# A change to a kernel

A Trainium2 kernel in Tile. Each change is traced through the code before it is run; then its result is given, and at the end why.

## The inputs

From the reference program:

~~~python
D_MODEL = 1024
BATCH = 1
SEQ = 1024
DEPTH = 1
POOL_WIDTH = D_MODEL // 2
POOL_GROUPS = 4
POOL_GROUP_DIM = POOL_WIDTH // POOL_GROUPS
POOL_WINDOWS = (2, 4, 8, 16)
ATTN_WIDTH = D_MODEL - POOL_WIDTH
N_DIFF_HEADS = 4
DIFF_HEAD_DIM = ATTN_WIDTH // (2 * N_DIFF_HEADS)
DIFF_V_DIM = 2 * DIFF_HEAD_DIM
IN_PROJ_WIDTH = POOL_WIDTH + 3 * ATTN_WIDTH
Q_BLOCK = 128
NUM_BUCKETS = 32
MAX_DISTANCE = 128
D_FF = 2816
CONV_WIDTH = 3
NORM_EPS = 1e-6
SUBLN_EPS = 1e-5
NEG_INF = -1e30
kernel_name = "hybrid_pool_diffattn_convffn"
_drawn_inputs = setup_inputs
def setup_inputs(seed: int = 0) -> dict:
    key = jax.random.key(seed)
    ks = jax.random.split(key, 20)
    f32 = jnp.float32
    nrm = lambda k, shape, s: jax.random.normal(k, shape, f32) * s
    return {
        "x": jax.random.normal(ks[0], (BATCH, SEQ, D_MODEL), f32),
        "norm_mix_g": 1.0 + nrm(ks[1], (DEPTH, D_MODEL), 0.02),
        "w_in": nrm(ks[2], (DEPTH, D_MODEL, IN_PROJ_WIDTH), D_MODEL ** -0.5),
        "pool_w": nrm(ks[3], (DEPTH, POOL_GROUPS, POOL_GROUP_DIM, POOL_GROUP_DIM), POOL_GROUP_DIM ** -0.5),
        "pool_scale": 1.0 + nrm(ks[4], (DEPTH, POOL_WIDTH), 0.1),
        "lambda_q1": nrm(ks[5], (DEPTH, DIFF_HEAD_DIM), 0.1),
        "lambda_k1": nrm(ks[6], (DEPTH, DIFF_HEAD_DIM), 0.1),
        "lambda_q2": nrm(ks[7], (DEPTH, DIFF_HEAD_DIM), 0.1),
        "lambda_k2": nrm(ks[8], (DEPTH, DIFF_HEAD_DIM), 0.1),
        "subln_g": 1.0 + nrm(ks[9], (DEPTH, DIFF_V_DIM), 0.02),
        "rel_bias": nrm(ks[10], (NUM_BUCKETS, N_DIFF_HEADS), 0.5),
        "w_out": nrm(ks[11], (DEPTH, D_MODEL, D_MODEL), D_MODEL ** -0.5),
        "norm_ffn_g": 1.0 + nrm(ks[12], (DEPTH, D_MODEL), 0.02),
        "ffn_w_in": nrm(ks[13], (DEPTH, D_MODEL, 2 * D_FF), D_MODEL ** -0.5),
        "ffn_conv_w": nrm(ks[14], (DEPTH, CONV_WIDTH, D_FF), CONV_WIDTH ** -0.5),
        "ffn_conv_b": nrm(ks[15], (DEPTH, D_FF), 0.01),
        "ffn_w_out": nrm(ks[16], (DEPTH, D_FF, D_MODEL), D_FF ** -0.5),
        "norm_final_g": 1.0 + nrm(ks[17], (D_MODEL,), 0.02),
    }
def setup_inputs(seed=0):
    import zlib
    import numpy as np
    out = dict(_drawn_inputs(seed))
    spreads = {}
    factors = {'lambda_q1': 60.075,
     'lambda_k2': 3.1,
     'subln_g': 5.376,
     'norm_ffn_g': 4.739,
     'ffn_conv_b': 26.335,
     'norm_final_g': 8.257}
    for name, (base, spread) in spreads.items():
        noise = np.random.default_rng([zlib.crc32(name.encode()), seed]).standard_normal(out[name].shape)
        drawn = base * np.exp(spread * noise) if base else spread * noise
        out[name] = __import__('jax').numpy.asarray(drawn.astype(out[name].dtype))
    for name, factor in factors.items():
        out[name] = (out[name] * factor).astype(out[name].dtype)
    return out
~~~

## The kernel

This version passes the check below.

~~~python
import math
from contextlib import ExitStack
import concourse.bass as bass
import concourse.tile as tile
from concourse import mybir
from concourse.masks import make_identity
from concourse._compat import with_exitstack
F32 = mybir.dt.float32
F32R = mybir.dt.float32r
AF = mybir.ActivationFunctionType
ALU = mybir.AluOpType
PSUM = bass.MemoryType.PSUM
P = 128
S = 1024
D = 1024
KC = D // P
NT = S // P
NH = 4
FF = 2816
NCT = FF // P
POOL_W = (2, 4, 8, 16)
EPS = 1e-6
SUB_EPS = 1e-5
LAM_INIT = 0.8 - 0.6 * math.exp(-0.3 * 0)
NEG = -1e30
TW = 384
DOWN = [3] * 6 + [4]
PRODUCTS = "1675243"
QK = 10
OUT_GROUPS = ((3, 2), (1, 0, 4), (5, 6, 7))
FIRST = ("q0", "k0", "v0")
LOADS = "x0 g x1 x2 q0 k0 s x3 v0"
SHARE = (5, 7)
PLAN = ("b0 a00 a01 q1 a02 k1 v1 a03 b1 p3 a10 q2 a11 a12 v2 a13 k2 p2 b2 a20 a21 q3 p0 a22 p1 a23 v3 k3 "
        "b3 a30 a31 a32 a33")
OUT_PLAN = "w0 x r00 r01 r02 r03 r04 r05 r06 r07 w1 r10 r11 r12 r13 r14 r15 r16 r17"
@with_exitstack
def trunk_kernel(ctx, tc, x, norm_mix_g, w_in, pool_w, rows, line, rel_bias, w_out, norm_ffn_g,
                 ffn_w_in, ffn_w_out, norm_final_g, onehot, out):
    nc = tc.nc
    x, out, w_in, w_out = x[0], out[0], w_in[0], w_out[0]
    ffn_w_in, ffn_w_out = ffn_w_in[0], ffn_w_out[0]
    scratch = nc.dram_tensor("bias_row", (NH, 512), F32).ap()
    act_d = nc.dram_tensor("act_rows", (FF, S), F32).ap()
    x1_d = nc.dram_tensor("x1_rows", (S, D), F32).ap()
    const = ctx.enter_context(tc.tile_pool(name="const", bufs=1))
    small = ctx.enter_context(tc.tile_pool(name="small", bufs=4))
    st_ws, st_slots, st_big, st_att = ExitStack(), ExitStack(), ExitStack(), ExitStack()
    slots = st_slots.enter_context(tc.tile_pool(name="slots", bufs=8))
    ws = st_ws.enter_context(tc.tile_pool(name="ws", bufs=2))
    big = st_big.enter_context(tc.tile_pool(name="big", bufs=4, side="right"))
    att = st_att.enter_context(tc.tile_pool(name="att", bufs=1))
    ps_a = ctx.enter_context(tc.tile_pool(name="ps_a", bufs=1, space=PSUM))
    def slot(dt, name):
        return slots.tile([P, S], dt, tag="y", name=name)
    def sc_ps(name):
        return ps_a.tile([P, 512], F32, tag="sc", bufs=3, name=name)
    def pv_ps(name):
        return ps_a.tile([P, 512], F32, tag="pv", bufs=1, name=name)
    def tp_ps(name):
        return ps_a.tile([P, 4, P], F32, tag="tp", bufs=2, name=name)
    def mm_ps(name):
        return ps_a.tile([P, 512], F32, tag="mm", bufs=2, name=name)
    def split(hi, lo, src, lo_eng=None):
        nc.scalar.copy(hi, src)
        (lo_eng or nc.gpsimd).tensor_tensor(lo, src, hi.bitcast(F32), op=ALU.subtract)
    def psplit(hi, lo, src):
        nc.scalar.copy(hi, src)
        nc.vector.tensor_tensor(lo, src, hi.bitcast(F32), op=ALU.subtract)
    def load_raw(src, name):
        if name in ("k0", "v0"):
            raw = slot(F32, f"raw_{name}").rearrange("p (k c) -> p k c", c=P)
        else:
            raw = ws.tile([P, KC, P], F32, tag="raw", bufs=1, name=f"raw_{name}")
        nc.sync.dma_start(raw, src)
        return raw
    def split_w(raw, name):
        if name == "v0":
            hi, lo = [slot(F32R, f"{n}_{name}").rearrange("p (k c) -> p k c", c=P) for n in ("whi", "wlo")]
        else:
            hi = ws.tile([P, KC, P], F32R, tag="whi", name=f"whi_{name}")
            lo = ws.tile([P, KC, P], F32R, tag="wlo", name=f"wlo_{name}")
        split(hi, lo, raw)
        return hi, lo
    def load_w(src, name):
        return split_w(load_raw(src, name), name)
    def newton(r, var, name):
        t = small.tile([P, 1], F32, tag="rt", name=f"rt_{name}")
        nc.vector.scalar_tensor_tensor(t, var, r, r, op0=ALU.mult, op1=ALU.mult)
        nc.vector.tensor_scalar(t, t, -0.5, 1.5, op0=ALU.mult, op1=ALU.add)
        r2 = small.tile([P, 1], F32, tag="rr", name=f"rr_{name}")
        nc.vector.tensor_tensor(r2, r, t, op=ALU.mult)
        return r2
    def row_rstd(src, sq, name):
        ss = small.tile([P, 1], F32, tag="ss", name=f"ss_{name}")
        nc.scalar.activation(sq, src, AF.Square, accum_out=ss)
        var = small.tile([P, 1], F32, tag="var", name=f"var_{name}")
        nc.vector.tensor_scalar(var, ss, 1.0 / D, EPS, op0=ALU.mult, op1=ALU.add)
        r = small.tile([P, 1], F32, tag="rs", name=f"rs_{name}")
        lg = small.tile([P, 1], F32, tag="lg", name=f"lg_{name}")
        nc.scalar.activation(lg, var, AF.Ln)
        nc.scalar.activation(r, lg, AF.Exp, scale=-0.5)
        return newton(r, var, name)
    def scale_rows(dst, src, r, g, share):
        if share:
            nc.vector.tensor_scalar(dst, src, r, None, op0=ALU.mult)
            nc.gpsimd.tensor_tensor(dst, dst, g, op=ALU.mult)
        else:
            nc.vector.scalar_tensor_tensor(dst, src, r, g, op0=ALU.mult, op1=ALU.mult)
    def to_channels(xn, hi, lo, t, name):
        for q in range(2):
            if name == "f" and q:
                tp = sc_ps(f"tp_{name}_{t}_{q}").rearrange("p (k c) -> p k c", c=P)
            else:
                tp = tp_ps(f"tp_{name}_{t}_{q}")
            for k in range(4):
                nc.tensor.transpose(tp[:, k, :], xn[:, (4 * q + k) * P:(4 * q + k + 1) * P], ident)
            psplit(hi[q][:, :, t * P:(t + 1) * P], lo[q][:, :, t * P:(t + 1) * P], tp)
    def mm3(ps, wh, wl, hh, hl, first, last):
        nc.tensor.matmul(ps, wh, hh, start=first, stop=False)
        nc.tensor.matmul(ps, wh, hl, start=False, stop=False)
        nc.tensor.matmul(ps, wl, hh, start=False, stop=last)
    nc.scalar.preload_act_table_set("natural_log_exp_and_others")
    ident = const.tile([P, P], F32, name="ident")
    make_identity(nc, ident)
    flip = const.tile([P, P], F32, name="flip")
    nc.gpsimd.memset(flip, 0.0)
    nc.gpsimd.affine_select(out=flip, in_=flip, compare_op=ALU.not_equal, fill=1.0, base=1 - P,
                            pattern=[[1, P]], channel_multiplier=1)
    ones = const.tile([P, P], F32R, name="ones")
    one_f = att.tile([P, P], F32, tag="vt", bufs=1, name="one_f")
    nc.vector.memset(one_f, 1.0)
    nc.vector.tensor_copy(ones, one_f)
    def w_in_src(c):
        return w_in[:, c * P:(c + 1) * P].rearrange("(k p) c -> p k c", p=P)
    def load_x(t):
        xt = att.tile([P, D], F32, tag="p", bufs=4, name=f"x_{t}")
        nc.sync.dma_start(xt, x[t * P:(t + 1) * P, :])
        return xt
    prow = att.tile([96, P], F32, tag="ln", bufs=3, name="prow")
    flat = att.tile([P, 276], F32, tag="ln", bufs=3, name="flat")
    lam_in = flat[:, 0:256].rearrange("p (j c) -> p j c", c=64)
    recfar = const.tile([P, 20], F32, name="recfar")
    rec_sb, far = recfar[:, 0:16], recfar[:, 16:20]
    rb = const.tile([33, NH], F32, name="rb")
    oh = att.tile([33, 512], F32, tag="ln", bufs=3, name="oh")
    def load_params():
        nc.vector.memset(rb[32:33, :], NEG)
        nc.sync.dma_start(rb[0:32, :], rel_bias)
        nc.sync.dma_start(oh, onehot)
        nc.sync.dma_start(flat, line.to_broadcast((P, 276)))
        nc.sync.dma_start(prow[0:93, :], rows)
    prm = const.tile([P, 96], F32, name="prm")
    gsub = const.tile([P, 1], F32, name="gsub")
    nlam = const.tile([P, 1], F32, name="nlam")
    def small_params():
        r_ps = sc_ps("r_ps")
        nc.tensor.matmul(r_ps[0:NH, :], rb, oh, start=True, stop=True)
        r_sb = att.tile([NH, 512], F32, tag="vt", bufs=1, name="r_sb")
        nc.vector.tensor_copy(r_sb, r_ps[0:NH, :])
        nc.sync.dma_start(scratch, r_sb)
        prm_ps = sc_ps("prm_ps")
        nc.tensor.transpose(prm_ps[:, 0:93], prow[0:93, :], ident[0:93, 0:93])
        nc.vector.tensor_copy(prm[:, 0:93], prm_ps[:, 0:93])
        nc.vector.tensor_scalar(gsub, prm[:, 92:93], 1.0 - LAM_INIT, None, op0=ALU.mult)
        nc.vector.tensor_copy(recfar, flat[:, 256:276])
        lam_s = const.tile([P, 2], F32, name="lam_s")
        lam_p = att.tile([P, 64], F32, tag="hank", bufs=1, name="lam_p")
        for j in range(2):
            nc.vector.tensor_tensor_reduce(lam_p, lam_in[:, 2 * j, :], lam_in[:, 2 * j + 1, :], 1.0, 0.0,
                                           ALU.mult, ALU.add, lam_s[:, j:j + 1])
        lam_e = const.tile([P, 2], F32, name="lam_e")
        nc.scalar.activation(lam_e, lam_s, AF.Exp)
        nc.vector.tensor_tensor(nlam, lam_e[:, 1:2], lam_e[:, 0:1], op=ALU.subtract)
        nc.vector.tensor_scalar(nlam, nlam, -LAM_INIT, None, op0=ALU.add)
    g_bc = att.tile([P, D], F32, tag="qk", bufs=QK, name="g_mix")
    hTh = [big.tile([P, 4, S], F32R, tag="h", name=f"hTh{q}") for q in range(2)]
    hTl = [big.tile([P, 4, S], F32R, tag="h", name=f"hTl{q}") for q in range(2)]
    def load_step(s):
        if s[0] == "x":
            xs[int(s[1])] = load_x(int(s[1]))
        elif s == "g":
            nc.sync.dma_start(g_bc, norm_mix_g.to_broadcast((P, D)))
        elif s == "s":
            load_params()
        else:
            first_raw[s] = load_raw(w_in_src(dict(q0=4, k0=8, v0=12)[s]), s)
    xs, first_raw, first_w, first_evac, first_ps = {}, {}, {}, {}, {}
    for s in LOADS.split():
        load_step(s)
    def first_bank(n, half):
        ps = (sc_ps if n == "v0" else mm_ps)(f"z_{n}_{half}")
        first_ps[n, half] = ps
        return ps
    def first_units(qt):
        half = qt // 2
        if half:
            if qt == 3:
                for n in FIRST:
                    proj_half(first_bank(n, 1), *first_w[n], 1)
                    with tc.high_priority():
                        first_evac[n](1, first_ps[n, 1])
            return
        for n in FIRST:
            if qt % 2 == 0:
                first_bank(n, half)
            ps = first_ps[n, half][:, (qt % 2) * 256:(qt % 2) * 256 + 256]
            wh, wl = first_w[n]
            cs = slice(qt * 256, qt * 256 + 256)
            for k in range(KC):
                mm3(ps, wh[:, k, :], wl[:, k, :], hTh[k // 4][:, k % 4, cs], hTl[k // 4][:, k % 4, cs],
                    k == 0, k == KC - 1)
            if qt % 2:
                with tc.high_priority():
                    first_evac[n](half, first_ps[n, half])
    SC = 64 ** -0.5
    def proj_half(ps, wh, wl, half):
        cs = slice(half * 512, half * 512 + 512)
        for k in range(KC):
            mm3(ps, wh[:, k, :], wl[:, k, :], hTh[k // 4][:, k % 4, cs], hTl[k // 4][:, k % 4, cs],
                k == 0, k == KC - 1)
    def inproj(c, name, evac):
        wh, wl = load_w(w_in_src(c), name)
        for half in range(2):
            ps = mm_ps(f"z_{name}_{half}")
            proj_half(ps, wh, wl, half)
            with tc.high_priority():
                evac(half, ps)
    def q_sink(h):
        q = [att.tile([P, S], F32R, tag="qk", bufs=QK, name=f"q{h}_{c}") for c in range(2)]
        def evac(half, ps):
            cs = slice(half * 512, half * 512 + 512)
            for c in range(2):
                hi = q[c][64 * c:64 * c + 64, cs]
                lo = q[c][64 - 64 * c:128 - 64 * c, cs]
                src = ps[64 * c:64 * c + 64, :]
                nc.scalar.mul(hi, src, SC)
                nc.vector.scalar_tensor_tensor(lo, src, SC, hi.bitcast(F32), op0=ALU.mult, op1=ALU.subtract)
        return q, evac
    def k_sink(h):
        kh = [(slot(F32R, f"kh{h}_{c}") if h == 1 else
               att.tile([P, S], F32R, tag="qk", bufs=QK, name=f"kh{h}_{c}")) for c in range(2)]
        kl = slot(F32R, f"kl{h}") if h == 1 else att.tile([P, S], F32R, tag="qk", bufs=QK, name=f"kl{h}")
        def evac(half, ps):
            cs = slice(half * 512, half * 512 + 512)
            for c in range(2):
                src = ps[64 * c:64 * c + 64, :]
                own = kh[c][64 * c:64 * c + 64, cs]
                nc.scalar.copy(own, src)
                nc.scalar.copy(kh[c][64 - 64 * c:128 - 64 * c, cs], src)
                nc.vector.tensor_tensor(kl[64 * c:64 * c + 64, cs], src, own.bitcast(F32), op=ALU.subtract)
        return (kh, kl), evac
    def v_sink(h):
        vh = att.tile([P, S], F32R, tag="qk", bufs=QK, name=f"vh{h}")
        if h == 1:
            vl = slot(F32R, f"vl{h}")
        else:
            vl = att.tile([P, S], F32R, tag="pl" if h == 3 else "qk", bufs=3 if h == 3 else QK, name=f"vl{h}")
        vh, vl = [a.rearrange("p (t e) -> p t e", e=P) for a in (vh, vl)]
        def evac(half, ps):
            vt = att.tile([P, 512], F32, tag="vt", bufs=1, name=f"vt{h}_{half}")
            nc.scalar.copy(vt, ps)
            tp = mm_ps(f"tpv{h}_{half}").rearrange("p (t e) -> p t e", e=P)
            for j in range(4):
                nc.tensor.transpose(tp[:, j, :], vt[:, j * P:(j + 1) * P], ident)
            psplit(vh[:, 4 * half:4 * half + 4, :], vl[:, 4 * half:4 * half + 4, :], tp)
        return (vh, vl), evac
    for t in range(NT):
        if t == 1:
            first_w.update({n: split_w(first_raw[n], n) for n in FIRST})
            q0, first_evac["q0"] = q_sink(0)
            k0, first_evac["k0"] = k_sink(0)
            v0, first_evac["v0"] = v_sink(0)
            small_params()
        if t not in xs:
            xs[t] = load_x(t)
        xt = xs[t]
        sq = att.tile([P, S], F32, tag="pl", bufs=3, name=f"sq_{t}")
        r = row_rstd(xt, sq, f"m{t}")
        scale_rows(xt, xt, r, g_bc, t in SHARE)
        with tc.high_priority():
            to_channels(xt, hTh, hTl, t, "m")
        if t % 2 == 1:
            first_units(t // 2)
    yT = [None] * 8
    def softmax_map(h, tb, i, c, q, kh, kl, s, negm, sums):
        w = (i + 1) * P
        near = P if i == 0 else (2 * P if i % 2 else 3 * P)
        ns = w - near
        chunks = [(ns, w)] + [(a, min(a + 512, ns)) for a in range(0, ns, 512)]
        mx = small.tile([P, 4], F32, tag="mx", bufs=6, name=f"mx{h}_{i}_{c}")
        for n, (a, b) in enumerate(chunks):
            o = sc_ps(f"s{h}_{i}_{c}_{n}")[:, 0:b - a]
            nc.tensor.matmul(o, q[c][:, i * P:(i + 1) * P], kh[c][:, a:b], start=True, stop=False)
            nc.tensor.matmul(o, q[c][64 * c:64 * c + 64, i * P:(i + 1) * P], kl[64 * c:64 * c + 64, a:b],
                             start=False, stop=True)
            if n == 0:
                nc.vector.tensor_tensor_reduce(s[:, a:b], o, tb[:, TW - near:], 1.0, -3.0e38,
                                               ALU.add, ALU.max, mx[:, 0:1])
            else:
                nc.vector.tensor_scalar(s[:, a:b], o, far[:, h:h + 1], mx[:, n - 1:n], op0=ALU.add,
                                        op1=ALU.max, accum_out=mx[:, n:n + 1])
        n = len(chunks) - 1
        nc.vector.tensor_scalar(negm[:, c:c + 1], mx[:, n:n + 1], -1.0, None, op0=ALU.mult)
        nc.scalar.activation(s[:, 0:w], s[:, 0:w], AF.Exp, bias=negm[:, c:c + 1], accum_out=sums[:, c:c + 1])
    def load_bias(h):
        tb = att.tile([P, TW], F32, tag="tb", bufs=1, name=f"tb{h}")
        hank = att.tile([P, TW], F32, tag="hank", bufs=1, name=f"hank{h}")
        nc.sync.dma_start(hank, bass.AP(scratch.tensor, scratch.offset + h * 512, [[1, P], [1, TW]]))
        hp = sc_ps(f"hp{h}")
        nc.tensor.matmul(hp[:, 0:TW], flip, hank, start=True, stop=True)
        nc.vector.tensor_copy(tb, hp[:, 0:TW])
        return tb
    def attention(h, j):
        tb, (q, kh, kl, vh, vl) = bias[h], qkv[h]
        if j == 0:
            yT[4 + h] = slot(F32, f"yT{4 + h}")
        y = yT[4 + h]
        a = []
        for i in (2 * j, 2 * j + 1):
            w = (i + 1) * P
            negm = small.tile([P, 2], F32, tag="negm", name=f"nm{h}_{i}")
            sums = small.tile([P, 2], F32, tag="sums", name=f"sm{h}_{i}")
            s = [att.tile([P, S], F32, tag="p", bufs=4, name=f"p{h}_{i}_{c}") for c in range(2)]
            for c in range(2):
                softmax_map(h, tb, i, c, q, kh, kl, s[c], negm, sums)
            r = small.tile([P, 2], F32, tag="rcp", name=f"rc{h}_{i}")
            nc.vector.reciprocal(r, sums)
            nc.vector.tensor_tensor(r[:, 1:2], r[:, 1:2], nlam, op=ALU.mult)
            nc.scalar.mul(s[1][:, 0:w], s[1][:, 0:w], r[:, 1:2])
            nc.vector.scalar_tensor_tensor(s[0][:, 0:w], s[0][:, 0:w], r[:, 0:1], s[1][:, 0:w],
                                           op0=ALU.mult, op1=ALU.add)
            if i % 2 == 0:
                nc.gpsimd.memset(s[0][:, w:w + P], 0.0)
            a.append(s[0])
        nk = 2 * j + 2
        pv = pv_ps(f"pv{h}_{j}")
        for kp in range(nk // 2):
            tp = tp_ps(f"tpa{h}_{j}_{kp}")
            for u in range(2):
                for v in range(2):
                    k = 2 * kp + u
                    nc.tensor.transpose(tp[:, 2 * u + v, :], a[v][:, k * P:(k + 1) * P], ident)
            ah = att.tile([P, 4, P], F32R, tag="ah", bufs=2, name=f"ah{h}_{j}_{kp}")
            al = att.tile([P, 4, P], F32R, tag="al", bufs=2, name=f"al{h}_{j}_{kp}")
            psplit(ah, al, tp)
            for u in range(2):
                k = 2 * kp + u
                mm3(pv[:, 0:256], vh[:, k, :], vl[:, k, :], ah[:, 2 * u:2 * u + 2, :],
                    al[:, 2 * u:2 * u + 2, :], k == 0, k == nk - 1)
        nc.scalar.copy(y[:, j * 256:(j + 1) * 256], pv[:, 0:256])
        if j % 2:
            cs = slice((j // 2) * 512, (j // 2) * 512 + 512)
            n = f"{h}_{j}"
            sq = att.tile([P, 512], F32, tag="ln", bufs=3, name=f"sq{n}")
            nc.scalar.activation(sq, y[:, cs], AF.Square)
            sh = att.tile([P, 512], F32R, tag="ah", bufs=2, name=f"sqh{n}")
            sl = att.tile([P, 512], F32R, tag="al", bufs=2, name=f"sql{n}")
            split(sh, sl, sq)
            ss = pv_ps(f"ss{n}")
            nc.tensor.matmul(ss, ones, sh, start=True, stop=False)
            nc.tensor.matmul(ss, ones, sl, start=False, stop=True)
            var = att.tile([P, 512], F32, tag="ln", bufs=3, name=f"va{n}")
            nc.vector.tensor_scalar(var, ss, 1.0 / P, SUB_EPS, op0=ALU.mult, op1=ALU.add)
            r = att.tile([P, 512], F32, tag="ln", bufs=3, name=f"r{n}")
            nc.scalar.activation(r, var, AF.Ln)
            nc.scalar.activation(r, r, AF.Exp, scale=-0.5)
            nc.vector.tensor_tensor(sq, r, r, op=ALU.mult)
            nc.vector.scalar_tensor_tensor(sq, sq, -0.5, var, op0=ALU.mult, op1=ALU.mult)
            nc.vector.scalar_tensor_tensor(r, sq, 1.5, r, op0=ALU.add, op1=ALU.mult)
            nc.vector.scalar_tensor_tensor(y[:, cs], y[:, cs], gsub, r, op0=ALU.mult, op1=ALU.mult)
    def pooling(g):
        w = POOL_W[g]
        pw = att.tile([P, TW], F32, tag="hank", bufs=1, name=f"pw{g}")[:, 0:P]
        nc.sync.dma_start(pw, pool_w[0, g])
        pwh = att.tile([P, P], F32R, tag="pwh", bufs=1, name=f"pwh{g}")
        pwl = att.tile([P, P], F32R, tag="pwl", bufs=1, name=f"pwl{g}")
        split(pwh, pwl, pw)
        z = att.tile([P, S], F32, tag="pl", bufs=3, name=f"z{g}")
        inproj(g, f"p{g}", lambda half, ps: nc.scalar.copy(z[:, half * 512:half * 512 + 512], ps))
        cur, sh, free = z, 1, None
        while sh < w:
            nxt = free or att.tile([P, S], F32, tag="pl", bufs=3, name=f"s{g}_{sh}")
            nc.vector.tensor_copy(nxt[:, 0:sh], cur[:, 0:sh])
            nc.vector.tensor_tensor(nxt[:, sh:], cur[:, sh:], cur[:, 0:S - sh], op=ALU.add)
            free = cur if cur is not z else None
            cur, sh = nxt, sh * 2
        fix = att.tile([P, 16], F32, tag="fix", bufs=1, name=f"fix{g}")
        nc.vector.tensor_tensor(fix[:, 0:w], cur[:, 0:w], rec_sb[:, 0:w], op=ALU.mult)
        nc.vector.scalar_tensor_tensor(cur, cur, 1.0 / w, z, op0=ALU.mult, op1=ALU.subtract)
        nc.vector.tensor_tensor(cur[:, 0:w], fix[:, 0:w], z[:, 0:w], op=ALU.subtract)
        ph = att.tile([P, S], F32R, tag="pl", bufs=3, name=f"ph{g}")
        pl = att.tile([P, S], F32R, tag="pl", bufs=3, name=f"plo{g}")
        split(ph, pl, cur)
        y = yT[g] = slot(F32, f"yT{g}")
        for half in range(2):
            cs = slice(half * 512, half * 512 + 512)
            yp = tp_ps(f"yp{g}_{half}").rearrange("p a b -> p (a b)")
            mm3(yp, pwh, pwl, ph[:, cs], pl[:, cs], True, True)
            nc.vector.tensor_scalar(y[:, cs], yp, prm[:, 88 + g:89 + g], None, op0=ALU.mult)
    bias = {}
    qkv = {h: [None] * 5 for h in range(NH)}
    qkv[0] = [q0, k0[0], k0[1], v0[0], v0[1]]
    def step(op, n, j):
        if op == "q":
            qkv[n][0], ev = q_sink(n)
            inproj(4 + n, f"q{n}", ev)
        elif op == "k":
            qkv[n][1:3], ev = k_sink(n)
            inproj(8 + n, f"k{n}", ev)
        elif op == "v":
            qkv[n][3:5], ev = v_sink(n)
            inproj(12 + n, f"v{n}", ev)
        elif op == "b":
            bias[n] = load_bias(n)
        elif op == "p":
            pooling(n)
        else:
            attention(n, j)
    for s in PLAN.split():
        step(s[0], int(s[1]), int(s[2:] or 0))
    st_big.close()
    wide = ctx.enter_context(tc.tile_pool(name="wide", bufs=14, side="right"))
    def u_tile(dt, name):
        return wide.tile([P, S], dt, tag="u", name=name)
    def e_tile(dt, name):
        return wide.tile([P, S], dt, tag="e", bufs=2, name=name)
    x1 = []
    def load_x1():
        for t in range(NT):
            xt = u_tile(F32, f"x1_{t}")
            nc.sync.dma_start(xt, x[t * P:(t + 1) * P, :])
            x1.append(xt)
    def split_y(k):
        yh, yl = u_tile(F32R, f"yh{k}"), u_tile(F32R, f"yl{k}")
        split(yh, yl, yT[k])
        return yh, yl
    def out_weights(gi):
        wo = []
        for n, k in enumerate(OUT_GROUPS[gi]):
            raw = att.tile([P, D], F32, tag="pl", bufs=3, name=f"wo_{k}")
            nc.sync.dma_start(raw, w_out[k * P:(k + 1) * P, :])
            if gi == 0 or n == 2:
                wh = ws.tile([P, D], F32R, tag="whi", name=f"woh_{k}")
                wl = ws.tile([P, D], F32R, tag="wlo", name=f"wol_{k}")
            else:
                wh, wl = slot(F32R, f"woh_{k}"), slot(F32R, f"wol_{k}")
            split(wh, wl, raw)
            wo.append(split_y(k) + (wh, wl))
        return wo
    def out_weights_last():
        wo = []
        home = (("e", 2, wide), ("rw", 2, mid), ("st", 2, mid))
        for (tag, bufs, pool), k in zip(home, OUT_GROUPS[2]):
            raw = mid.tile([P, D], F32, tag="cv", bufs=2, name=f"wo_{k}")
            nc.sync.dma_start(raw, w_out[k * P:(k + 1) * P, :])
            wh, wl = [pool.tile([P, D], F32R, tag=tag, bufs=bufs, name=f"wo{n}_{k}") for n in "hl"]
            split(wh, wl, raw)
            wo.append(split_y(k) + (wh, wl))
        return wo
    def out_rows(gi, wo, t):
        ts = slice(t * P, (t + 1) * P)
        for half in range(2):
            cs = slice(half * 512, half * 512 + 512)
            ps = mm_ps(f"o_{gi}_{t}_{half}")
            for n, (yh, yl, wh, wl) in enumerate(wo):
                nc.tensor.matmul(ps, yh[:, ts], wh[:, cs], start=n == 0, stop=False)
                nc.tensor.matmul(ps, yh[:, ts], wl[:, cs], start=False, stop=False)
                nc.tensor.matmul(ps, yl[:, ts], wh[:, cs], start=False, stop=n == len(wo) - 1)
            nc.vector.tensor_tensor(x1[t][:, cs], x1[t][:, cs], ps, op=ALU.add)
    wo = {}
    for s in OUT_PLAN.split():
        if s[0] == "w":
            wo[int(s[1])] = out_weights(int(s[1]))
        elif s[0] == "x":
            load_x1()
        else:
            out_rows(int(s[1]), wo[int(s[1])], int(s[2]))
    st_att.close()
    mid = ctx.enter_context(tc.tile_pool(name="mid", bufs=1, side="right"))
    g_bc2 = mid.tile([P, D], F32, tag="gt", name="g_ffn")
    nc.sync.dma_start(g_bc2, norm_ffn_g.to_broadcast((P, D)))
    wo[2] = out_weights_last()
    st_ws.close()
    st_slots.close()
    h2 = ctx.enter_context(tc.tile_pool(name="h2", bufs=14))
    BLOCKS = ("b11", "b21", "b22", "t1", "t2", "t3", "t4")
    bh = {b: h2.tile([P, 4, 512], F32R, tag="h2", name=f"{b}h") for b in BLOCKS}
    bl = {b: h2.tile([P, 4, 512], F32R, tag="h2", name=f"{b}l") for b in BLOCKS}
    def norm2(t):
        xt = x1[t]
        ss = small.tile([P, 2], F32, tag="ss2", name=f"ssf_{t}")
        junk = pv_ps(f"junk_{t}")
        for half in range(2):
            nc.scalar.activation(junk, xt[:, half * 512:half * 512 + 512], AF.Square,
                                 accum_out=ss[:, half:half + 1])
        nc.scalar.dma_start(x1_d[t * P:(t + 1) * P, :], xt)
        var = small.tile([P, 1], F32, tag="var", name=f"varf_{t}")
        nc.vector.tensor_scalar(var, ss[:, 0:1], 1.0 / D, EPS, op0=ALU.mult, op1=ALU.add)
        nc.vector.scalar_tensor_tensor(var, ss[:, 1:2], 1.0 / D, var, op0=ALU.mult, op1=ALU.add)
        r = small.tile([P, 1], F32, tag="rs", name=f"rsf_{t}")
        lg = small.tile([P, 1], F32, tag="lg", name=f"lgf_{t}")
        nc.scalar.activation(lg, var, AF.Ln)
        nc.scalar.activation(r, lg, AF.Exp, scale=-0.5)
        r = newton(r, var, f"f{t}")
        nc.vector.scalar_tensor_tensor(xt, xt, r, g_bc2, op0=ALU.mult, op1=ALU.mult)
    def to_block(src, b, j):
        tp = (sc_ps if b[0] == "t" else tp_ps)(f"tp_{b}_{j}")
        if b[0] == "t":
            tp = tp.rearrange("p (k c) -> p k c", c=P)
        for k in range(4):
            nc.tensor.transpose(tp[:, k, :], src[:, k * P:(k + 1) * P], ident)
        psplit(bh[b][:, :, j * P:(j + 1) * P], bl[b][:, :, j * P:(j + 1) * P], tp)
    def pair_blocks(j):
        xe, xo = x1[2 * j], x1[2 * j + 1]
        e0, e1, o0, o1 = xe[:, 0:512], xe[:, 512:1024], xo[:, 0:512], xo[:, 512:1024]
        ta = mid.tile([P, S], F32, tag="cv", bufs=2, name=f"ta{j}")
        tb = mid.tile([P, S], F32, tag="cv", bufs=2, name=f"tb{j}")
        t1, t2, t3, t4 = ta[:, 0:512], ta[:, 512:1024], tb[:, 0:512], tb[:, 512:1024]
        eng = nc.vector if j == NT // 2 - 1 else nc.gpsimd
        eng.tensor_tensor(t1, o0, e0, op=ALU.subtract)
        nc.gpsimd.tensor_tensor(t3, o1, o0, op=ALU.subtract)
        eng.tensor_tensor(t2, o1, t1, op=ALU.subtract)
        eng.tensor_tensor(t4, e1, t2, op=ALU.subtract)
        to_block(o1, "b22", j)
        for b, src in (("t1", t1), ("t3", t3), ("t2", t2), ("t4", t4)):
            to_block(src, b, j)
    for t in range(NT):
        out_rows(2, wo[2], t)
        norm2(t)
        with tc.high_priority():
            if t % 2 == 0:
                to_block(x1[t][:, 0:512], "b11", t // 2)
                to_block(x1[t][:, 512:1024], "b21", t // 2)
            else:
                pair_blocks(t // 2)
    def blocks(t):
        return t.rearrange("p (b k c) -> p b k c", b=2, c=P)
    def up_weights(ct):
        raw = []
        for n, c in (("u", NCT + ct), ("g", ct)):
            r = mid.tile([P, KC * P], F32, tag="rw", bufs=2, name=f"r{n}{ct}")
            src = ffn_w_in[:, c * P:(c + 1) * P].rearrange("(k p) c -> p k c", p=P)
            nc.sync.dma_start(r.rearrange("p (k c) -> p k c", c=P), src)
            raw.append(r)
        u, g = raw
        a11, a12, a21, a22 = u[:, 0:512], u[:, 512:1024], g[:, 0:512], g[:, 512:1024]
        sa = mid.tile([P, S], F32, tag="st", bufs=2, name=f"sa{ct}")
        sb = mid.tile([P, S], F32, tag="st", bufs=2, name=f"sb{ct}")
        s1, s2, s3, s4 = sa[:, 0:512], sa[:, 512:1024], sb[:, 0:512], sb[:, 512:1024]
        nc.gpsimd.tensor_tensor(s1, a21, a22, op=ALU.add)
        nc.vector.tensor_tensor(s2, s1, a11, op=ALU.subtract)
        nc.vector.tensor_tensor(s4, a12, s2, op=ALU.subtract)
        nc.gpsimd.tensor_tensor(s3, a11, a21, op=ALU.subtract)
        uh, ul = u_tile(F32R, f"uh{ct}"), u_tile(F32R, f"ul{ct}")
        split(uh, ul, u)
        gt = u_tile(F32R, f"gt{ct}")
        split(gt[:, 0:512], gt[:, 512:1024], a22, nc.vector)
        sh = []
        for n, t in (("a", sa), ("b", sb)):
            h, l = u_tile(F32R, f"s{n}h{ct}"), u_tile(F32R, f"s{n}l{ct}")
            split(h, l, t, nc.vector)
            sh.append((blocks(h), blocks(l)))
        (ah, al), (bh_, bl_), (uh, ul), gb = sh[0], sh[1], (blocks(uh), blocks(ul)), blocks(gt)
        return {"1": (uh[:, 0], ul[:, 0], "b11"), "2": (uh[:, 1], ul[:, 1], "b21"), "3": (bh_[:, 1], bl_[:, 1], "b22"),
                "4": (gb[:, 0], gb[:, 1], "t4"), "5": (ah[:, 0], al[:, 0], "t1"), "6": (ah[:, 1], al[:, 1], "t2"),
                "7": (bh_[:, 0], bl_[:, 0], "t3")}
    def product(ps, op, start):
        wh, wl, b = op
        for k in range(4):
            for n, (w, h) in enumerate(((wh, bh[b]), (wh, bl[b]), (wl, bh[b]))):
                nc.tensor.matmul(ps, w[:, k, :], h[:, k, :], start=start and k == 0 and n == 0,
                                 stop=k == 3 and n == 2, skip_group_check=not start)
    def token_half(t, a):
        return t.rearrange("p (j a c) -> p a j c", a=2, c=P)[:, a]
    def ffn_up(ct, w):
        p1 = mm_ps(f"p1_{ct}")
        p6 = sc_ps(f"p6_{ct}")
        p7 = tp_ps(f"p7_{ct}").rearrange("p a b -> p (a b)")
        bank = {"1": p1, "2": p1, "6": p6, "5": p6, "3": p6, "7": p7, "4": p7}
        ea, eb = e_tile(F32, f"ea{ct}"), e_tile(F32, f"eb{ct}")
        e1, u2, u4 = ea[:, 0:512], eb[:, 0:512], eb[:, 512:1024]
        g = mid.tile([P, S], F32, tag="gt", name=f"g{ct}")
        cv = mid.tile([P, S], F32, tag="cv", bufs=2, name=f"cv{ct}")
        v3 = lambda t: t.rearrange("p (j c) -> p j c", c=P)
        for n in PRODUCTS:
            product(bank[n], w[n], n in "167")
            if n == "1":
                nc.scalar.copy(e1, p1)
            elif n == "6":
                nc.vector.tensor_tensor(p6, e1, p6, op=ALU.add)
                nc.scalar.copy(u2, p6)
            elif n == "5":
                nc.scalar.copy(u4, p6)
                nc.vector.tensor_tensor(token_half(g, 1), v3(u4), v3(p7), op=ALU.add)
            elif n == "4":
                nc.vector.tensor_tensor(token_half(g, 0), v3(u2), v3(p7), op=ALU.add)
                c0, c1, c2 = [prm[:, j * NCT + ct:j * NCT + ct + 1] for j in range(3)]
                nc.scalar.activation(cv, g, AF.Identity, bias=prm[:, 66 + ct:67 + ct], scale=c2)
                nc.vector.scalar_tensor_tensor(cv[:, 1:S], g[:, 0:S - 1], c1, cv[:, 1:S],
                                               op0=ALU.mult, op1=ALU.add)
                nc.vector.scalar_tensor_tensor(cv[:, 2:S], g[:, 0:S - 2], c0, cv[:, 2:S],
                                               op0=ALU.mult, op1=ALU.add)
                nc.scalar.activation(cv, cv, AF.Silu)
        for a, ps in ((0, p1), (1, p6)):
            nc.vector.tensor_tensor(token_half(cv, a), token_half(cv, a), v3(ps), op=ALU.mult)
        nc.scalar.dma_start(act_d[ct * P:(ct + 1) * P, :], cv)
    w_next = up_weights(0)
    for ct in range(NCT):
        w_now = w_next
        if ct + 1 < NCT:
            w_next = up_weights(ct + 1)
        ffn_up(ct, w_now)
    xr = []
    def load_x1_back():
        for t in range(NT):
            xt = u_tile(F32, f"xr_{t}")
            nc.vector.tensor_copy(xt[:, 0:1], last_w)
            nc.sync.dma_start(xt, x1_d[t * P:(t + 1) * P, :])
            xr.append(xt)
    def pair_of(src, name, tag, eng):
        raw = mid.tile([P, S], F32, tag=tag, bufs=2, name=f"r{name}")
        nc.sync.dma_start(raw, src)
        t = h2.tile([P, 2, S], F32R, tag="h2", name=name)
        split(t[:, 0, :], t[:, 1, :], raw, eng)
        return t[:, 0, :], t[:, 1, :]
    def finish(t):
        o = u_tile(F32, f"o_{t}")
        pool_path = t % 2 == 0
        if pool_path:
            xg = u_tile(F32, f"xg_{t}")
            nc.gpsimd.tensor_tensor(xg, xr[t], g_bc3, op=ALU.mult)
        ss = small.tile([P, 2], F32, tag="ss2", name=f"ss2_{t}")
        for half in range(2):
            cs = slice(half * 512, half * 512 + 512)
            nc.scalar.activation(o[:, cs], xr[t][:, cs], AF.Square, accum_out=ss[:, half:half + 1])
        var = small.tile([P, 1], F32, tag="var", name=f"varl_{t}")
        nc.vector.tensor_scalar(var, ss[:, 0:1], 1.0 / D, EPS, op0=ALU.mult, op1=ALU.add)
        nc.vector.scalar_tensor_tensor(var, ss[:, 1:2], 1.0 / D, var, op0=ALU.mult, op1=ALU.add)
        sd = small.tile([P, 1], F32, tag="lg", name=f"sd_{t}")
        nc.scalar.activation(sd, var, AF.Sqrt)
        r = small.tile([P, 1], F32, tag="rs", name=f"rsl_{t}")
        nc.vector.reciprocal(r, sd)
        r = newton(r, var, f"l{t}")
        if pool_path:
            nc.scalar.mul(o, xg, r)
            nc.sync.dma_start(out[t * P:(t + 1) * P, :], o)
            return
        for half in range(2):
            cs = slice(half * 512, half * 512 + 512)
            nc.vector.scalar_tensor_tensor(o[:, cs], xr[t][:, cs], r, g_bc3[:, cs], op0=ALU.mult, op1=ALU.mult)
            nc.sync.dma_start(out[t * P:(t + 1) * P, cs], o[:, cs])
    def ffn_down(ops, gi, last):
        for t in range(NT):
            ts = slice(t * P, (t + 1) * P)
            for half in range(2):
                cs = slice(half * 512, half * 512 + 512)
                ps = sc_ps(f"fo_{gi}_{t}_{half}")
                for n, (ah, al, wh, wl) in enumerate(ops):
                    nc.tensor.matmul(ps, ah[:, ts], wh[:, cs], start=n == 0, stop=False)
                    nc.tensor.matmul(ps, ah[:, ts], wl[:, cs], start=False, stop=False)
                    nc.tensor.matmul(ps, al[:, ts], wh[:, cs], start=False, stop=n == len(ops) - 1)
                nc.vector.tensor_tensor(xr[t][:, cs], xr[t][:, cs], ps, op=ALU.add)
            if last:
                finish(t)
    g_bc3 = mid.tile([P, D], F32, tag="gt", name="g_fin")
    nc.sync.dma_start(g_bc3, norm_final_g.unsqueeze(0).to_broadcast((P, D)))
    last_w = w_now["3"][0][:, 0, 0:1].bitcast(F32)
    ct = 0
    for gi, n in enumerate(DOWN):
        ops = []
        for c in range(ct, ct + n):
            rows = slice(c * P, (c + 1) * P)
            ops.append(pair_of(act_d[rows, :], f"a{c}", "st", nc.vector)
                       + pair_of(ffn_w_out[rows, :], f"w{c}", "rw", nc.gpsimd))
        ct += n
        if gi == 0:
            load_x1_back()
        if gi == 2:
            warm = small.tile([P, 1], F32, tag="warm", bufs=1, name="warm")
            nc.scalar.activation(warm, xr[0][:, 0:1], AF.Sqrt, bias=1.0, scale=0.0)
        ffn_down(ops, gi, gi == len(DOWN) - 1)
_OUTS = [((1, 1024, 1024), 'float32')]
def _tables():
    import numpy as np
    onehot = np.zeros((33, 512), np.float32)
    for m in range(512):
        n = TW - 1 - m
        if n < 0:
            onehot[32, m] = 1.0
        elif n < 16:
            onehot[n, m] = 1.0
        else:
            b = 16 + int(np.float32(np.log(np.float32(n) / np.float32(16.0))) / np.float32(math.log(8.0))
                         * np.float32(16.0))
            onehot[min(b, 31), m] = 1.0
    rec = (np.float32(1.0) / np.arange(1, 17, dtype=np.float32)).reshape(1, 16)
    return onehot, rec
def _arrays(a):
    import numpy as np
    onehot, rec = _tables()
    a = {n: np.asarray(v) for n, v in a.items()}
    rows = np.concatenate([a[n].reshape(-1, P) for n in ('ffn_conv_w', 'ffn_conv_b', 'pool_scale', 'subln_g')])
    line = np.concatenate([a[n].reshape(1, -1) for n in ('lambda_q1', 'lambda_k1', 'lambda_q2', 'lambda_k2')]
                          + [rec, a['rel_bias'][31:32]], axis=1)
    return [('x', a['x']), ('norm_mix_g', a['norm_mix_g']), ('w_in', a['w_in']), ('pool_w', a['pool_w']),
            ('rows', rows), ('line', line), ('rel_bias', a['rel_bias']), ('w_out', a['w_out']),
            ('norm_ffn_g', a['norm_ffn_g']), ('ffn_w_in', a['ffn_w_in']), ('ffn_w_out', a['ffn_w_out']),
            ('norm_final_g', a['norm_final_g']), ('onehot', onehot)]
def kernel(**inputs):
    import numpy as _np
    import concourse.bacc as _bacc
    import concourse.tile as _tile
    from concourse import mybir as _mybir
    from concourse.bass_utils import run_bass_kernel_spmd as _run
    nc = _bacc.Bacc("TRN2", target_bir_lowering=False, num_devices=1)
    arrays, args = {}, []
    for name, a in _arrays(inputs):
        a = _np.ascontiguousarray(a)
        arrays[f"in_{name}_dram"] = a
        args.append(nc.dram_tensor(f"in_{name}_dram", a.shape, _mybir.dt.from_np(a.dtype), kind="ExternalInput").ap())
    for i, (shape, dtype) in enumerate(_OUTS):
        dt = _mybir.dt.from_np(_np.dtype(dtype))
        args.append(nc.dram_tensor(f"out_{i}_dram", shape, dt, kind="ExternalOutput").ap())
    with _tile.TileContext(nc, schedule_with_timeline_sim=True) as tc:
        trunk_kernel(tc, *args)
    r = _run(nc, [arrays], core_ids=[0])
    return r.results[0]["out_0_dram"]
~~~

## The check

Each version is built for the chip and then run in the instruction-level simulator with its race detector on. The run must end, and the outputs must be finite and agree with the reference within bounds. A version can fail by a data race, a semaphore race, a deadlock, NaN or inf, wrong values, a read of memory that it has not written, or a refusal by the build. The simulator fills memory that was never written with NaN and refuses most reads of bytes that still belong to an earlier tile. Tile gives a tile its slot at its first write; tiles of one tag take their slots in the order in which the code first writes them, while other ready work may be reordered; a deadlock over slots is found when the kernel is built.

## Change 1, to the kernel above

~~~diff
--- before.py
+++ after.py
@@ -33,7 +33,7 @@
 SHARE = (5, 7)
 PLAN = ("b0 a00 a01 q1 a02 k1 v1 a03 b1 p3 a10 q2 a11 a12 v2 a13 k2 p2 b2 a20 a21 q3 p0 a22 p1 a23 v3 k3 "
         "b3 a30 a31 a32 a33")
-OUT_PLAN = "w0 x r00 r01 r02 r03 r04 r05 r06 r07 w1 r10 r11 r12 r13 r14 r15 r16 r17"
+OUT_PLAN = "w0 r00 r01 r02 r03 r04 r05 r06 r07 w1 r10 r11 r12 r13 r14 r15 r16 r17 w2"
 @with_exitstack
 def trunk_kernel(ctx, tc, x, norm_mix_g, w_in, pool_w, rows, line, rel_bias, w_out, norm_ffn_g,
                  ffn_w_in, ffn_w_out, norm_final_g, onehot, out):
@@ -420,46 +420,38 @@
     for s in PLAN.split():
         step(s[0], int(s[1]), int(s[2:] or 0))
     st_big.close()
-    wide = ctx.enter_context(tc.tile_pool(name="wide", bufs=14, side="right"))
+    st_att.close()
+    wide = ctx.enter_context(tc.tile_pool(name="wide", bufs=10, side="right"))
+    mid = ctx.enter_context(tc.tile_pool(name="mid", bufs=2, side="right"))
     def u_tile(dt, name):
         return wide.tile([P, S], dt, tag="u", name=name)
+    def x_tile(dt, name):
+        return wide.tile([P, S], dt, tag="x", bufs=4, name=name)
     def e_tile(dt, name):
         return wide.tile([P, S], dt, tag="e", bufs=2, name=name)
-    x1 = []
-    def load_x1():
-        for t in range(NT):
-            xt = u_tile(F32, f"x1_{t}")
-            nc.sync.dma_start(xt, x[t * P:(t + 1) * P, :])
-            x1.append(xt)
-    def split_y(k):
-        yh, yl = u_tile(F32R, f"yh{k}"), u_tile(F32R, f"yl{k}")
-        split(yh, yl, yT[k])
-        return yh, yl
+    x1 = [None] * NT
     def out_weights(gi):
         wo = []
         for n, k in enumerate(OUT_GROUPS[gi]):
-            raw = att.tile([P, D], F32, tag="pl", bufs=3, name=f"wo_{k}")
+            raw = e_tile(F32, f"wo_{k}")
             nc.sync.dma_start(raw, w_out[k * P:(k + 1) * P, :])
-            if gi == 0 or n == 2:
+            if gi == 2:
+                wh, wl = [mid.tile([P, D], F32R, tag="st", name=f"wo{c}_{k}") if n == 2 else
+                          u_tile(F32R, f"wo{c}_{k}") for c in "hl"]
+            elif gi == 0 or n == 2:
                 wh = ws.tile([P, D], F32R, tag="whi", name=f"woh_{k}")
                 wl = ws.tile([P, D], F32R, tag="wlo", name=f"wol_{k}")
             else:
                 wh, wl = slot(F32R, f"woh_{k}"), slot(F32R, f"wol_{k}")
             split(wh, wl, raw)
-            wo.append(split_y(k) + (wh, wl))
-        return wo
-    def out_weights_last():
-        wo = []
-        home = (("e", 2, wide), ("rw", 2, mid), ("st", 2, mid))
-        for (tag, bufs, pool), k in zip(home, OUT_GROUPS[2]):
-            raw = mid.tile([P, D], F32, tag="cv", bufs=2, name=f"wo_{k}")
-            nc.sync.dma_start(raw, w_out[k * P:(k + 1) * P, :])
-            wh, wl = [pool.tile([P, D], F32R, tag=tag, bufs=bufs, name=f"wo{n}_{k}") for n in "hl"]
-            split(wh, wl, raw)
-            wo.append(split_y(k) + (wh, wl))
+            yh, yl = [u_tile(F32R, f"y{c}{k}") for c in "hl"]
+            split(yh, yl, yT[k], nc.vector if gi == 2 else nc.gpsimd)
+            wo.append((yh, yl, wh, wl))
         return wo
     def out_rows(gi, wo, t):
         ts = slice(t * P, (t + 1) * P)
+        xt = x1[t] = x_tile(F32, f"x1_{gi}_{t}")
+        nc.sync.dma_start(xt, (x1_d if gi else x)[ts, :])
         for half in range(2):
             cs = slice(half * 512, half * 512 + 512)
             ps = mm_ps(f"o_{gi}_{t}_{half}")
@@ -467,20 +459,17 @@
                 nc.tensor.matmul(ps, yh[:, ts], wh[:, cs], start=n == 0, stop=False)
                 nc.tensor.matmul(ps, yh[:, ts], wl[:, cs], start=False, stop=False)
                 nc.tensor.matmul(ps, yl[:, ts], wh[:, cs], start=False, stop=n == len(wo) - 1)
-            nc.vector.tensor_tensor(x1[t][:, cs], x1[t][:, cs], ps, op=ALU.add)
+            nc.vector.tensor_tensor(xt[:, cs], xt[:, cs], ps, op=ALU.add)
+        if gi < 2:
+            nc.scalar.dma_start(x1_d[ts, :], xt)
     wo = {}
     for s in OUT_PLAN.split():
         if s[0] == "w":
             wo[int(s[1])] = out_weights(int(s[1]))
-        elif s[0] == "x":
-            load_x1()
         else:
             out_rows(int(s[1]), wo[int(s[1])], int(s[2]))
-    st_att.close()
-    mid = ctx.enter_context(tc.tile_pool(name="mid", bufs=1, side="right"))
-    g_bc2 = mid.tile([P, D], F32, tag="gt", name="g_ffn")
+    g_bc2 = mid.tile([P, D], F32, tag="gt", bufs=1, name="g_ffn")
     nc.sync.dma_start(g_bc2, norm_ffn_g.to_broadcast((P, D)))
-    wo[2] = out_weights_last()
     st_ws.close()
     st_slots.close()
     h2 = ctx.enter_context(tc.tile_pool(name="h2", bufs=14))
@@ -527,13 +516,13 @@
             to_block(src, b, j)
     for t in range(NT):
         out_rows(2, wo[2], t)
-        norm2(t)
         with tc.high_priority():
+            norm2(t)
             if t % 2 == 0:
                 to_block(x1[t][:, 0:512], "b11", t // 2)
                 to_block(x1[t][:, 512:1024], "b21", t // 2)
-            else:
-                pair_blocks(t // 2)
+        if t % 2:
+            pair_blocks(t // 2)
     def blocks(t):
         return t.rearrange("p (b k c) -> p b k c", b=2, c=P)
     def up_weights(ct):
@@ -554,11 +543,11 @@
         nc.gpsimd.tensor_tensor(s3, a11, a21, op=ALU.subtract)
         uh, ul = u_tile(F32R, f"uh{ct}"), u_tile(F32R, f"ul{ct}")
         split(uh, ul, u)
-        gt = u_tile(F32R, f"gt{ct}")
+        gt = x_tile(F32R, f"gt{ct}")
         split(gt[:, 0:512], gt[:, 512:1024], a22, nc.vector)
         sh = []
         for n, t in (("a", sa), ("b", sb)):
-            h, l = u_tile(F32R, f"s{n}h{ct}"), u_tile(F32R, f"s{n}l{ct}")
+            h, l = (u_tile if n == "a" else x_tile)(F32R, f"s{n}h{ct}"), u_tile(F32R, f"s{n}l{ct}")
             split(h, l, t, nc.vector)
             sh.append((blocks(h), blocks(l)))
         (ah, al), (bh_, bl_), (uh, ul), gb = sh[0], sh[1], (blocks(uh), blocks(ul)), blocks(gt)
@@ -580,7 +569,7 @@
         bank = {"1": p1, "2": p1, "6": p6, "5": p6, "3": p6, "7": p7, "4": p7}
         ea, eb = e_tile(F32, f"ea{ct}"), e_tile(F32, f"eb{ct}")
         e1, u2, u4 = ea[:, 0:512], eb[:, 0:512], eb[:, 512:1024]
-        g = mid.tile([P, S], F32, tag="gt", name=f"g{ct}")
+        g = mid.tile([P, S], F32, tag="gt", bufs=1, name=f"g{ct}")
         cv = mid.tile([P, S], F32, tag="cv", bufs=2, name=f"cv{ct}")
         v3 = lambda t: t.rearrange("p (j c) -> p j c", c=P)
         for n in PRODUCTS:
@@ -625,10 +614,10 @@
         split(t[:, 0, :], t[:, 1, :], raw, eng)
         return t[:, 0, :], t[:, 1, :]
     def finish(t):
-        o = u_tile(F32, f"o_{t}")
+        o = x_tile(F32, f"o_{t}")
         pool_path = t % 2 == 0
         if pool_path:
-            xg = u_tile(F32, f"xg_{t}")
+            xg = e_tile(F32, f"xg_{t}")
             nc.gpsimd.tensor_tensor(xg, xr[t], g_bc3, op=ALU.mult)
         ss = small.tile([P, 2], F32, tag="ss2", name=f"ss2_{t}")
         for half in range(2):
@@ -663,7 +652,7 @@
                 nc.vector.tensor_tensor(xr[t][:, cs], xr[t][:, cs], ps, op=ALU.add)
             if last:
                 finish(t)
-    g_bc3 = mid.tile([P, D], F32, tag="gt", name="g_fin")
+    g_bc3 = mid.tile([P, D], F32, tag="gt", bufs=1, name="g_fin")
     nc.sync.dma_start(g_bc3, norm_final_g.unsqueeze(0).to_broadcast((P, D)))
     last_w = w_now["3"][0][:, 0, 0:1].bitcast(F32)
     ct = 0
~~~

### Trace

1. The hunks, in diff order.
   - `OUT_PLAN`: the `x` step goes and `w2` is appended after `r17`.
   - Pools: `st_att.close()` moves ahead of `wide`. `wide` default bufs goes 14 to 10, `x_tile` adds tag "x" with bufs 4, and `mid` opens earlier with default bufs 2.
   - `out_weights`: the raw moves from `att` "pl" to `wide` "e". Group 2 weights go to "u", and to `mid` "st" for n == 2. The group 2 y lows are made on `nc.vector`. `load_x1`, `split_y` and `out_weights_last` go.
   - `out_rows`: each call loads an "x" tile from `x` or `x1_d`, and stores it to `x1_d` for gi < 2.
   - `g_bc2`, `g`, `g_bc3`: explicit bufs=1 on "gt".
   - `norm2` moves inside high priority and `pair_blocks` moves out of it.
   - `up_weights`: `gt` and `sbh` move to "x".
   - `finish`: `o` moves to "x" and `xg` to "e".

2. Space. Does any phase grow? `wide` was 14 + 2 slots of 4 KiB; it is now 10 + 4 + 2, again 16 slots, 64 KiB. `mid` holds gt 4, cv 8, rw 8, st 8 = 28 KiB, as before, because "gt" carries bufs=1 at all three sites. The FFN phase keeps `h2` at 14 × 8 = 112 KiB, so its total does not change. During the out phase `slots` 32 + `ws` 20 + 64 + 28 = 144 KiB plus const and small, far below 208 KiB. Nothing grows.

3. Does any code after the early `st_att.close()` still use `att`? The former use was `raw = att.tile(... tag="pl")` in `out_weights`, now `e_tile`. `attention`, `pooling` and `load_bias` are only called from the `PLAN` loop, and the sinks from it and from the `for t in range(NT)` loop before it, which both end earlier. The parameters kept for later, `prm`, `recfar`, `gsub`, live in `const`. `att` is the top of the left side (slots, ws, att), so closing it first keeps stack order. `mid` reuses part of its range after the close, as it did before.

4. "u" slots in the out phase.
   - w0 writes yh3, yl3, yh2, yl2: 4.
   - w1 writes yh/yl for 1, 0, 4: 6, total 10. All fit without waiting.
   - w2 writes woh_5, wol_5, yh5, yl5 into the four freed after r07. Then woh_6, wol_6, yh6, yl6, yh7, yl7 take the six freed after r17.

   Every release is by an `out_rows` that the code writes earlier and that needs nothing from w2. No cycle.

5. "slots" in w1. At the end of `PLAN` all eight are yT0..yT7. The splits of yT3 and yT2 free two, which woh_1 and wol_1 take. The split of yT1 frees the one for woh_0. wol_0 then needs one more, and yT0 is released by `split(yh, yl, yT[k], ...)`, which the code writes after wol_0. Is that a cycle? yh0 and yl0 are of another tag ("u") with free slots, and their source is ready. The scheduler may take that work ahead of the blocked subtract, and then the slot of yT0 comes free. yh0 and yl0 depend on neither woh_0 nor wol_0. In the new version they need not wait for a "u" slot either, since all ten are there. Closed.

6. "whi"/"wlo" in `ws`: woh_3 and woh_2 fill two. woh_4 waits for r07, which needs only "x" tiles and w0. "e": raws wo_3, wo_2, wo_1, wo_0, wo_4, wo_5... rotate over two. wo_4's raw can sit until `ws` frees and wo_5's takes the other slot. Each raw's release is its own split, whose destinations come from earlier row steps. No cycle.

7. "x" in the out phase.
   - First trips: x1_0_0..x1_0_3 take four slots. x1_0_4 waits for the `nc.scalar.dma_start(x1_d[ts, :], xt)` of t = 0, which follows its two adds.
   - gi = 1, t = 0: the load reads `x1_d` rows 0..127, which the gi = 0 store wrote.
   - Last trips: x1_2_0..3 take four, and x1_2_4 needs one of them back, such as x1_2_0. That tile is read by `to_block` b11/b21 and by `pair_blocks(0)`, which needs only x1_2_1. Three of the four slots at most are needed for that. Progress holds through t = 7.

8. DRAM order on `x1_d`. The Trainium skill's DMA page says neither queue nor engine orders two DMAs and only the completion semaphore does. The stores go out on scalar and the loads on sync. Is each pair ordered? All accesses are traced on one tensor with exact row ranges, and Tile records RAW, WAR and WAW and waits on completion. The chain per row block is store gi0, load gi1, adds, store gi1, load gi2, adds, store in `norm2`, load back. Each store also depends by data on the load before it. Closed by the access history plus the tile data dependency.

9. Values: gi 0 starts from `x` and adds channels 3, 2. gi 1 adds 1, 0, 4 and gi 2 adds 5, 6, 7. Each group is added once. `norm2` stores xt before `scalar_tensor_tensor(xt, xt, r, g_bc2...)` overwrites it, so `x1_d` ends with the residual sum. `x1[t]` in `norm2` and `pair_blocks` is the gi = 2 tile, set by `xt = x1[t] = ...`.

10. Closing `ws` and `slots` before `h2`: w2 was traced earlier, and its weights and y pairs live in `wide` and `mid`. Group 2's `out_rows` therefore reads nothing from the closed range. yT5..yT7 are read by splits traced before the close, and the `h2` writes wait for them.

11. Priority change. `pair_blocks` at normal priority shares "tp" (b22) and "sc" (t1..t4) with the rest. b22 of pair 0 precedes b11 of j = 1 in code, and b22 waits only for `norm2(1)`. ta and tb take both "cv" slots and free after their four transposes. cv0 comes after. g0 waits on "gt" until `norm2(7)` has read `g_bc2`. sa0 and sb0 wait on woh_7 and wol_7 until the last rows. All waits point backwards in code.

12. FFN loop. Per ct, "u" takes uh, ul, sah, sal, sbl = 5 and "x" takes gt, sbh = 2. Two generations are exactly 10 and 4. ct = 2 is traced before `ffn_up(1)` but waits only on `ffn_up(0)`, traced before it. A middle trip is the same, and ct = 21 is the last. gt0 and sbh0 wait for two of x1_2_4..7 to leave "x", which `pair_blocks` does.

13. Down phase. xr_0..xr_7 need 8 of 10 "u" slots. Five come free after `ffn_up(20)` and the rest after `ffn_up(21)`. `last_w` is element 0 of `bh_[:, 1]`, now an "x" tile (sbh21). It is written by its split, and its slot is retained until the eighth copy has read it. The next "x" tiles are o_0.., traced after that. xg uses "e" after ea21 and eb21 are released, two rotating. Its readers finish at `nc.scalar.mul(o, xg, r)`. o_4 waits for o_0's output DMA.

14. Operand legality. The new gpsimd and vector operands are SBUF tiles. `split(yh, yl, yT[k], nc.vector)` reads SBUF only, so the page's bar on GpSimd touching PSUM is not met. The F32R tiles used by matmul are still written by `nc.scalar.copy` and a subtract, and shapes stay [128, 1024].

15. Weighing. No fault was found. The riskiest new access is the round trip of the residual through `x1_d` on two queues, closed by the row-exact tracked dependencies and the chain in step 8. Second is the exact fit of "u" and "x", closed in steps 4, 7 and 12. The forecast is that the version passes.

Verdict before the run: it passes the check (chance of passing: 87 in 100).

### Result

The version passed the check. It also gave the right result on a Trainium2 chip.

## Why change 1 passed

A near version deadlocked:

~~~text
DeadlockException: Deadlock detected!
Tile ru1_4455 (needed by I-4456, InstDMACopy from kernel.py::533) is waiting for a slot of tag 'rw' of pool 'mid' (bufs=2); all of that tag's slots are held by rg0_4432, ru0_4430.
Tile o_2_1_0_3932 (needed by I-3933, InstMatmult from kernel.py::459) is waiting for a slot of tag 'mm' of pool 'ps_a' (bufs=2); all of that tag's slots are held by o_2_0_0_3876, o_2_0_1_3887.
Tile wo_7_3843 (needed by I-3844, InstDMACopy from kernel.py::437) is waiting for a slot of tag 'e' of pool 'wide' (bufs=2); all of that tag's slots are held by yh6_3839, yl6_3840.
[cut]
~~~

From that version to this one:

~~~diff
--- before.py
+++ after.py
@@ -445,5 +445,5 @@
                 wh, wl = slot(F32R, f"woh_{k}"), slot(F32R, f"wol_{k}")
             split(wh, wl, raw)
-            yh, yl = [(e_tile if k == 6 else u_tile)(F32R, f"y{c}{k}") for c in "hl"]
+            yh, yl = [u_tile(F32R, f"y{c}{k}") for c in "hl"]
             split(yh, yl, yT[k], nc.vector if gi == 2 else nc.gpsimd)
             wo.append((yh, yl, wh, wl))
@@ -517,11 +517,11 @@
     for t in range(NT):
         out_rows(2, wo[2], t)
-        norm2(t)
         with tc.high_priority():
+            norm2(t)
             if t % 2 == 0:
                 to_block(x1[t][:, 0:512], "b11", t // 2)
                 to_block(x1[t][:, 512:1024], "b21", t // 2)
-            else:
-                pair_blocks(t // 2)
+        if t % 2:
+            pair_blocks(t // 2)
     def blocks(t):
         return t.rearrange("p (b k c) -> p b k c", b=2, c=P)
~~~

The easiest place to break is tag "e" of `wide`, with two slots. `raw = e_tile(F32, f"wo_{k}")` passes every `w_out` row block through it, so in the out phase at least one of the two slots must keep coming free through a raw's own `split(wh, wl, raw)`. In the near version `e_tile if k == 6 else u_tile` put yh6 and yl6 there. They are read by every `out_rows(2, ...)` up to t = 7, and each of those accumulates all three operands, woh_7 and wol_7 among them. Those two are split from raw wo_7, which needs an "e" slot.

The message prints that: wo_7 waits for "e", held by yh6 and yl6. o_2_1_0 waits for "mm", held by o_2_0_0 and o_2_0_1, the first row's banks, which cannot finish without wo_7. The ru1 wait on "rw" is likely downstream.

Here `yh, yl = [u_tile(F32R, f"y{c}{k}") for c in "hl"]` keeps long-lived tiles out of "e". Group 2 then takes woh/wol for 5 and 6 and yh/yl for 5, 6 and 7: 10 "u" tiles for `bufs=10`. Four slots come back after r07 and six after r17, both written earlier. woh_7 and wol_7 sit in `mid` "st". The rule, from the check's text and the message, is that a slot is granted at first write and freed only after its tile's last use. The priority hunk is not needed to explain the message. Reverting it alone is not run.

The trace in hindsight. The forecast was right. Steps 4 and 6 decided it: ten "u" tiles, and each "e" raw freed by its own split. Step 7, "Three of the four slots at most are needed for that", is a loose bound: freeing x1_2_0 needs two, x1_2_0 and x1_2_1. Step 6, "whose destinations come from earlier row steps", is not true of every raw: woh_1, wol_1, woh_0 and wol_0 take slots freed by the splits of yT tiles, as step 5 says, and the slots of woh_3, wol_3, woh_2, wol_2, woh_7 and wol_7 come from no row step. Step 11, "free after their four transposes": `to_block` makes four per block and ta and tb each hold two blocks, so eight each, sixteen in all. Step 8 rested on a guess that Tile tracks `x1_d` by exact row ranges. The simulator pass settles that no race was detected there, not how fine the tracking is. Step 5 rested on reordering around the blocked wol_0 write, and the build settles that it completes. Step 15 ranked the DRAM round trip first; the near version broke on "e", whose count step 15 leaves out.

To carry over. When a change sends staging loads through a small tag, list every tile of that tag and check that its slots cannot all be held by tiles that must live until work that needs a later staging load of the same tag.
